# A change to a kernel

A Trainium2 kernel in Tile. Each change is traced through the code before it is run; then its result is given, and at the end why.

## The inputs

From the reference program:

~~~python
D_MODEL = 1024
BATCH = 1
SEQ = 512
DEPTH = 1
D_MIX = D_MODEL
D_RNN = D_MIX // 2
RNN_BLOCKS = 8
RNN_BW = D_RNN // RNN_BLOCKS
CONV_W = 4
RG_C = 8.0
D_ATT = D_MIX - D_RNN
HEAD_DIM = 64
N_HEADS = D_ATT // HEAD_DIM
Q_BLOCK = 128
D_FF = 2816
N_IN = 2 * D_RNN + 3 * D_ATT
EPS = 1e-6
kernel_name = "hybrid_rglru_stickbreaking_macaron"
_drawn_inputs = setup_inputs
def setup_inputs(seed: int = 0) -> dict:
    key = jax.random.key(seed)
    ks = jax.random.split(key, 24)
    f32 = jnp.float32
    def nrm(k, shape, scale):
        return jax.random.normal(k, shape, f32) * scale
    def gain(k, n):
        return 1.0 + 0.02 * jax.random.normal(k, (DEPTH, n), f32)
    a_base = jax.random.uniform(ks[13], (DEPTH, D_RNN), f32, 0.9, 0.999)
    s = a_base ** (1.0 / RG_C)
    rg_lambda = jnp.log(s) - jnp.log1p(-s)
    return {
        "x": nrm(ks[0], (BATCH, SEQ, D_MODEL), 1.0),
        "ffn1_norm": gain(ks[1], D_MODEL),
        "ffn1_w_gate": nrm(ks[2], (DEPTH, D_MODEL, D_FF), D_MODEL ** -0.5),
        "ffn1_w_up": nrm(ks[3], (DEPTH, D_MODEL, D_FF), D_MODEL ** -0.5),
        "ffn1_w_down": nrm(ks[4], (DEPTH, D_FF, D_MODEL), D_FF ** -0.5),
        "mix_norm": gain(ks[5], D_MODEL),
        "w_in": nrm(ks[6], (DEPTH, D_MODEL, N_IN), D_MODEL ** -0.5),
        "conv_w": nrm(ks[7], (DEPTH, CONV_W, D_RNN), CONV_W ** -0.5),
        "conv_b": nrm(ks[8], (DEPTH, D_RNN), 0.01),
        "rg_w_a": nrm(ks[9], (DEPTH, RNN_BLOCKS, RNN_BW, RNN_BW), RNN_BW ** -0.5),
        "rg_b_a": nrm(ks[10], (DEPTH, D_RNN), 0.01),
        "rg_w_x": nrm(ks[11], (DEPTH, RNN_BLOCKS, RNN_BW, RNN_BW), RNN_BW ** -0.5),
        "rg_b_x": nrm(ks[12], (DEPTH, D_RNN), 0.01),
        "rg_lambda": rg_lambda,
        "q_norm": gain(ks[14], HEAD_DIM),
        "k_norm": gain(ks[15], HEAD_DIM),
        "rnn_out_norm": gain(ks[16], D_RNN),
        "attn_out_norm": gain(ks[17], D_ATT),
        "w_out": nrm(ks[18], (DEPTH, D_MIX, D_MODEL), D_MIX ** -0.5),
        "ffn2_norm": gain(ks[19], D_MODEL),
        "ffn2_w_gate": nrm(ks[20], (DEPTH, D_MODEL, D_FF), D_MODEL ** -0.5),
        "ffn2_w_up": nrm(ks[21], (DEPTH, D_MODEL, D_FF), D_MODEL ** -0.5),
        "ffn2_w_down": nrm(ks[22], (DEPTH, D_FF, D_MODEL), D_FF ** -0.5),
    }
def setup_inputs(seed=0):
    import zlib
    import numpy as np
    out = dict(_drawn_inputs(seed))
    spreads = {}
    factors = {'ffn1_norm': 5.355,
     'mix_norm': 2.892,
     'rg_b_a': 64.0,
     'rg_b_x': 64.0,
     'q_norm': 8.0,
     'k_norm': 8.0,
     'rnn_out_norm': 133.124,
     'attn_out_norm': 137.052,
     'ffn2_norm': 30.559,
     'conv_b': 6.765}
    for name, (base, spread) in spreads.items():
        noise = np.random.default_rng([zlib.crc32(name.encode()), seed]).standard_normal(out[name].shape)
        drawn = base * np.exp(spread * noise) if base else spread * noise
        out[name] = __import__('jax').numpy.asarray(drawn.astype(out[name].dtype))
    for name, factor in factors.items():
        out[name] = (out[name] * factor).astype(out[name].dtype)
    return out
~~~

## The kernel

This version passes the check below. Parts that the changes do not touch are left out, as marked.

~~~python
from contextlib import ExitStack, nullcontext
import concourse.bass as bass
import concourse.tile as tile
from concourse import mybir
from concourse.masks import make_identity
from concourse._compat import with_exitstack
F32 = mybir.dt.float32
F32R = mybir.dt.float32r
BF16 = mybir.dt.bfloat16
AF = mybir.ActivationFunctionType
ALU = mybir.AluOpType
PSUM = bass.MemoryType.PSUM
P = 128
T = 512
D = 1024
KD = D // P
DFF = 2816
NF = DFF // P
DR = 512
NJ = DR // P
NB = T // P
HD = 64
NH = 8
EPS = 1e-6
RG_C = 8.0
PLAIN = 6
CHUNKS = [6, 6, 6, 4]
TH = T // 2
BETWEEN = (0, 2, 4, 6, 8, 10, 11, 12)
WARM = 9
STEPS = "ZFZFZWZFWZWFZWZPWZFWZWZPWZFWZWPWFCWFPCCSCR"
C_G1, C_GM, C_G2 = 0, 8, 16
C_CW, C_CB, C_BA, C_BX, C_LAM = 24, 40, 44, 48, 52
C_RN, C_AN, C_QN, C_KN = 56, 60, 64, 65
NVEC = 66
# ... lines 36 to 52 left out
):
    nc = tc.nc
    const = ctx.enter_context(tc.tile_pool(name="const", bufs=1))
    wpool = ctx.enter_context(tc.tile_pool(name="wpool", bufs=3))
    xpool = ctx.enter_context(tc.tile_pool(name="xpool", bufs=1))
    stat = ctx.enter_context(tc.tile_pool(name="stat", bufs=2))
    banks = {}
    def psum(name, **tags):
        if banks:
            banks.pop("stack").close()
        banks["stack"] = ExitStack()
        banks["pool"] = banks["stack"].enter_context(
            tc.tile_pool(name=f"ps_{name}", bufs=1, space=PSUM, reuse_waits="tile")
        )
        banks["tags"] = tags
    def f32(ap):
        return ap.bitcast(F32)
    def bank(name, tag="b"):
        return banks["pool"].tile([P, T], F32, tag=tag, name=name, bufs=banks["tags"][tag])
    mhalf = const.tile([P, 8], F32, tag="mhalf", name="mhalf")
    nc.vector.memset(mhalf, -0.5)
    vec = const.tile([P, NVEC], F32, tag="vec", name="vec")
    nc.scalar.dma_start(vec, vecs)
    warm = const.tile([P, 8], F32, tag="warm", name="warm")
    nc.scalar.activation(warm, mhalf, AF.Sigmoid)
    ones = const.tile([P, P], F32, tag="ones", name="ones")
    nc.vector.memset(ones, 1.0)
    ident = const.tile([P, P], F32, tag="ident", name="ident")
    make_identity(nc, ident)
    fut = const.tile([P, P], F32, tag="fut", name="fut")
# ... lines 83 to 87 left out
    for src, n in ((ident, "ident_b"), (fut, "fut_b")):
        t = const.tile([P, 2, P], BF16, tag=n, name=n)
        for half in range(2):
            for to in range(2):
                nc.vector.tensor_copy(t[to * HD : (to + 1) * HD, half, :], src[half * HD : (half + 1) * HD, :])
        halves_b.append(t)
    ident_b, fut_b = halves_b
    x = [xpool.tile([P, T], F32, tag=f"x{k}", name=f"x{k}") for k in range(KD)]
    def weights(src, name, n=KD * P, rows=1):
        raw = wpool.tile([P, n], F32, tag="wr", name=f"r_{name}")
        nc.sync.dma_start(raw if rows == 1 else raw.rearrange("p (k m) -> p k m", k=rows), src)
        return parts(raw, name, n)
    def parts(raw, name, n):
        hi = wpool.tile([P, n], F32R, tag="wh", name=f"h_{name}", bufs=4)
        nc.scalar.copy(hi, raw)
        lo = wpool.tile([P, n], F32R, tag="wl", name=f"l_{name}", bufs=4)
        nc.vector.tensor_sub(lo, raw, f32(hi))
        return hi, lo
    def weights_early(*args):
        with tc.high_priority(offset=200):
            return weights(*args)
    def mm3(out_, wh, wl, ah, al, start, stop):
        nc.tensor.matmul(out_, wh, ah, start=start, stop=False)
        nc.tensor.matmul(out_, wh, al, start=False, stop=False)
        return nc.tensor.matmul(out_, wl, ah, start=False, stop=stop)
    class Normed:
        def __init__(self, name):
            self.name = name
            self.h, self.l = {}, {}
            self.acc = None
        def add(self, xk, gain, j):
            n = self.name
            h = xpool.tile([P, T], F32R, tag="xh", name=f"xh_{n}{j}", bufs=8)
            high = nc.scalar.activation(h, xk, AF.Copy, scale=gain)
            l = xpool.tile([P, T], F32R, tag="xl", name=f"xl_{n}{j}", bufs=8)
            nc.vector.scalar_tensor_tensor(
                l, xk, gain, f32(h), op0=ALU.mult, op1=ALU.subtract
            )
            self.h[j], self.l[j] = h, l
            return high
        def square(self, xk, j, engine=None):
            n = self.name
            if self.acc is None:
                self.acc = stat.tile([P, T], F32, tag="sqa", name=f"sqa_{n}", bufs=1)
                nc.scalar.activation(self.acc, xk, AF.Square)
            else:
                sq = stat.tile([P, T], F32, tag="sq", name=f"sq_{n}{j}")
                nc.scalar.activation(sq, xk, AF.Square)
                (engine or nc.gpsimd).tensor_add(self.acc, self.acc, sq)
        def rsqrt(self, dim, tag="y"):
            n = self.name
            pt = self.pt = bank(f"pst_{n}", tag)
            for b in range(NB):
                self.summed = nc.tensor.matmul(
                    pt[:, b : b + 1],
                    self.acc[:, b * P : (b + 1) * P],
                    ones[:, 0:1],
                    start=True,
                    stop=True,
                )
            m = stat.tile([P, NB], F32, tag="m", name=f"m_{n}")
            nc.vector.tensor_scalar(
                m, pt[:, 0:NB], 1.0 / dim, EPS, op0=ALU.mult, op1=ALU.add
            )
            r = stat.tile([P, NB], F32, tag="r", name=f"r_{n}")
            nc.gpsimd.tensor_tensor(r, m, mhalf[:, 0:NB], op=ALU.pow)
            self.r = r
        def spread(self, same=False):
            n, r = self.name, self.r
            pt = self.pt if same else bank(f"psr_{n}", "y")
            for b in range(NB):
                self.spreading = nc.tensor.transpose(
                    pt[:, b * P : (b + 1) * P], r[:, b : b + 1].to_broadcast([P, P]), ident
                )
            rb = stat.tile([P, T], F32, tag="rb", name=f"rb_{n}", bufs=1)
            nc.scalar.copy(rb, pt)
            self.rb = rb
    B11, B21, B22, T1, T2, T3, T4 = range(7)
    def ffn(name, xn, wg, wu, wd, first, done):
        def products(f, between=None, tag="b"):
            n = f"{name}{f}"
            c = f % 2 * KD * P
            gh, gl = weights(wg[f // 2][:, c : c + KD * P], f"g{n}")
            uh, ul = weights(wu[f // 2][:, c : c + KD * P], f"u{n}")
            pg, pu = (bank(f"{p}{n}", tag) for p in ("pg", "pu"))
            each = ((pg, gh, gl), (pu, uh, ul))
            order = [(e, k) for e in each for k in range(KD)]
            if f == 0:
                order = [(e, k) for k in range(KD) for e in each]
            for i, ((pt, wh, wl), k) in enumerate(order):
                s = slice(k * P, (k + 1) * P)
                mm3(pt, wh[:, s], wl[:, s], xn.h[k], xn.l[k], k == 0, k == KD - 1)
                if between and i == KD - 1:
                    between()
            return pg, pu
        if first:
            ahead = first()
            ahead.append(products(len(ahead), tag="y"))
        else:
            ahead = [products(0), products(1)]
            xn.rsqrt(D)
            ahead.append(products(len(ahead), xn.spread, "y"))
        rb = xn.rb
        with tc.tile_pool(name=f"ffn_{name}", bufs=1, reuse_waits="tile") as fp:
            def flat(ap):
                return ap.rearrange("p c t -> p (c t)")
            def pair_tiles(p):
                n = f"{name}{p}"
                g = fp.tile([P, 4, TH], F32, tag="g", name=f"gg{n}", bufs=2)
                u = fp.tile([P, 4, TH], F32, tag="u", name=f"uu{n}")
                return g, u
            def split(u, p, i):
                n = f"{name}{p}"
                h = fp.tile([P, 2, T], F32R, tag=f"hh{i}", name=f"hh{n}")
                l = fp.tile([P, 2, T], F32R, tag=f"hl{i}", name=f"hl{n}")
                for t in range(2):
                    src = flat(u[:, 2 * t : 2 * t + 2, :])
                    nc.scalar.copy(h[:, t, :], src)
                    nc.vector.tensor_sub(l[:, t, :], src, f32(h[:, t, :]))
                return [(h[:, t, :], l[:, t, :]) for t in range(2)]
            def plain(p, i):
                g, u = pair_tiles(p)
                for t in range(2):
                    f = 2 * p + t
                    if f == len(ahead):
                        ahead.append(products(f))
                    gg, uu = flat(g[:, 2 * t : 2 * t + 2, :]), flat(u[:, 2 * t : 2 * t + 2, :])
                    pg, pu = ahead[f]
                    nc.vector.tensor_mul(gg, pg, rb)
                    nc.scalar.activation(gg, gg, AF.Silu)
                    nc.vector.tensor_mul(uu, pu, rb)
                    last = nc.vector.tensor_mul(uu, uu, gg)
                    if f < PLAIN - 2:
                        plain.last = last
                return split(u, p, i)
            held = {}
            def operands():
                extra = [6]
                def tiles(n):
                    if extra[0]:
                        extra[0] -= 1
                        i = extra[0]
                        return [fp.tile([P, 2, TH], F32R, tag=f"x{c}{i}", name=f"x{c}_{n}") for c in "hl"]
                    return [
                        xpool.tile([P, 2, TH], F32R, tag=f"x{c}", name=f"x{c}_{n}", bufs=8) for c in "hl"
                    ]
                for k in range(KD // 2):
                    n = f"s{name}{k}"
                    b = fp.tile([P, 8, TH], F32, tag="b", name=f"b{n}")
                    for kk, o in ((2 * k, b[:, 0:2, :][:, ::-1, :]), (2 * k + 1, b[:, 2:4, :])):
                        h, l = (f32(p[kk]).rearrange("p (c t) -> p c t", c=2) for p in (xn.h, xn.l))
                        nc.vector.tensor_add(o, h, l)
                        nc.vector.tensor_mul(o, o, rb.rearrange("p (c t) -> p c t", c=2))
                    nc.vector.tensor_sub(
                        b[:, 4:8:2, :], b[:, 1:4:2, :], b[:, 0:1, :].to_broadcast([P, 2, TH])
                    )
                    for o, t, m in ((5, 4, 3), (7, 5, 2)):
                        nc.vector.scalar_tensor_tensor(
                            b[:, o, :], b[:, t, :], -1.0, b[:, m, :], op0=ALU.mult, op1=ALU.subtract
                        )
                    for s in (B11, B22, T2, T4):
                        if s == T4 and k % 2:
                            h, l, o = *operands.last, 1
                        else:
                            h, l = tiles(f"{n}_{s}")
                            o = 0
                        w = 1 if s == T4 else 2
                        if w == 1:
                            operands.last = h, l
                        src = b[:, s + 1 : s + 1 + w, :]
                        nc.scalar.copy(h[:, o : o + w, :], src)
                        nc.vector.tensor_sub(l[:, o : o + w, :], src, f32(h[:, o : o + w, :]))
                        for i in range(w):
                            held[k, s + i] = h[:, o + i, :], l[:, o + i, :]
            def matrix(w, c, p):
                n = f"{c}{name}{p}"
                q = 4 * P
                raw = fp.tile([P, 4, q], F32, tag="raw", name=f"r{n}", bufs=3)
                nc.sync.dma_start(raw, w[p].rearrange("p (s w) -> p s w", s=4))
                sums = fp.tile([P, 3, q], F32, tag="sums", name=f"s{n}", bufs=2)
                with tc.issue_after(plain.last.ins):
                    nc.vector.tensor_add(sums[:, 1, :], raw[:, 2, :], raw[:, 0, :])
                s1 = raw[:, 0, :]
                nc.vector.tensor_add(s1, s1, raw[:, 1, :])
                nc.vector.tensor_add(sums[:, 0, :], raw[:, 2, :], s1)
                nc.vector.tensor_add(sums[:, 2, :], raw[:, 3, :], sums[:, 0, :])
                groups = [
                    [raw[:, 2:4, :]],
                    [sums[:, 0:1, :], raw[:, 0:1, :]],
                    [sums[:, 1:3, :]],
                    [raw[:, 1:2, :]],
                ]
                ws = []
                def get(group):
                    if group < len(ws):
                        return ws[group]
                    width = sum(a.shape[1] for a in groups[group]) * q
                    hi = wpool.tile([P, width], F32R, tag="wh", name=f"h_{n}{group}", bufs=4)
                    lo = wpool.tile([P, width], F32R, tag="wl", name=f"l_{n}{group}", bufs=4)
                    o = 0
                    for a in groups[group]:
                        a = flat(a)
                        to = slice(o, o + a.shape[1])
                        nc.scalar.copy(hi[:, to], a)
                        nc.vector.tensor_sub(lo[:, to], a, f32(hi[:, to]))
                        o += a.shape[1]
                    ws.append((hi, lo))
                    return hi, lo
                px, py = (bank(f"p{i}{n}", "b")[:, :TH] for i in "xy")
                def product(pt, group, half, b, start):
                    wh, wl = get(group)
                    for k in range(KD // 2):
                        s = slice((half * 4 + k) * P, (half * 4 + k + 1) * P)
                        bh, bl = held[k, b]
                        for i, (l, r) in enumerate(((wh, bh), (wh, bl), (wl, bh))):
                            nc.tensor.matmul(
                                pt, l[:, s], r, start=start and k == 0 and i == 0,
                                stop=k == KD // 2 - 1 and i == 2, skip_group_check=True,
                            )
                return [
                    (px, 0, 0, B11, True), (py, 0, 1, B21, True),
                    (px, 1, 0, T2, False), (py, 1, 1, T1, True),
                    (px, 2, 0, T3, False), (py, 2, 1, B22, False),
                    (px, 3, 0, T4, False),
                ], product
            def fast(p, i, between):
                g, u = pair_tiles(p)
                def keep(o, c):
                    def after(pt):
                        nc.scalar.copy(o[:, c, :], pt)
                    return after
                def add(o, c):
                    def after(pt):
                        nc.vector.tensor_add(o[:, c, :], pt, o[:, c, :])
                    return after
                def last_gate(pt):
                    nc.scalar.activation(g[:, 2, :], pt, AF.Silu, scale=-1.0)
                both = {}
                for c, w, o, end in (("g", wg, g, last_gate), ("u", wu, u, keep(u, 2))):
                    after = [keep(o, 0), add(o, 0), keep(o, 1), keep(o, 3), add(o, 3), add(o, 1), end]
                    steps, product = matrix(w, c, p)
                    both[c] = [(product, *z) for z in zip(steps, after)]
                between = iter(between)
                for z, c in enumerate("g0 g1 u0 u1 g2 g3 u2 u3 g4 g5 u4 g6 u5 u6".split()):
                    if z in BETWEEN:
                        next(between, lambda: None)()
                    product, step, after = both[c[0]][int(c[1])]
                    product(*step)
                    after(step[0])
                    if c == "g5":
                        nc.scalar.activation(flat(g[:, 0:2, :]), flat(g[:, 0:2, :]), AF.Silu)
                        nc.scalar.activation(g[:, 3, :], g[:, 3, :], AF.Silu, scale=-1.0)
                nc.vector.tensor_mul(u[:, 0:2, :], u[:, 0:2, :], g[:, 0:2, :])
                nc.vector.scalar_tensor_tensor(
                    u[:, 2:4, :], u[:, 2:4, :], -1.0, g[:, 2:4, :], op0=ALU.mult, op1=ALU.mult
                )
                return split(u, p, i)
            def down(f0, nf, hs):
                last = f0 + nf == NF
                two = None
                def block(k):
                    nonlocal two
                    n = f"{name}{f0}_{k}"
                    per = 2 if last else 1
                    if k % per == 0:
                        src = wd[k : k + per, :, f0 * P : (f0 + nf) * P].rearrange("k p m -> p k m")
                        two = weights(src, f"d{n}", per * nf * P, per)
                    wh, wl = (w[:, k % per * nf * P : (k % per + 1) * nf * P] for w in two)
                    cuts = (0, 3 * P, T) if last and done is None and k == KD - 1 else (0, T)
                    for t0, t1 in zip(cuts, cuts[1:]):
                        t = slice(t0, t1)
                        pt = bank(f"pd{n}_{t0}", "y")
                        for i in range(nf):
                            s = slice(i * P, (i + 1) * P)
                            mm3(pt[:, t], wh[:, s], wl[:, s], hs[i][0][:, t], hs[i][1][:, t], i == 0, i == nf - 1)
                        nc.vector.scalar_tensor_tensor(
                            x[k][:, t], pt[:, t], 0.5, x[k][:, t], op0=ALU.mult, op1=ALU.add
                        )
                        if last and done is None:
                            nc.sync.dma_start(out[:, k, t], x[k][:, t])
                    if last and done is not None:
                        done(k)
                return [lambda k=k: block(k) for k in range(KD)]
            f0, rest = 0, []
            for nf in CHUNKS:
                hs = []
                for i in range(nf // 2):
                    p = f0 // 2 + i
                    hs += plain(p, i) if 2 * p < PLAIN else fast(p, i, rest)
                    rest = []
                rest = down(f0, nf, hs)
                f0 += nf
                if f0 <= PLAIN or f0 == NF:
                    for step in rest:
                        step()
                    rest = []
                if f0 == PLAIN:
                    operands()
    psum("ffn_a", b=4, y=4)
    pt = bank("warm")
    for _ in range(WARM):
        nc.tensor.matmul(pt[:, :P], ones, ones, start=True, stop=True)
    n1 = Normed("a")
    def first_products():
        with tc.tile_pool(name="first", bufs=1, reuse_waits="tile") as fi:
            ws = [(w, f) for f in range(3) for w in (wg1, wu1)]
            raw, hi, lo, pts = [], [], [], []
            last = None
            for i in range(len(ws)):
                raw.append(fi.tile([P, KD * P], F32, tag=f"wr{i}", name=f"first_r{i}"))
                hi.append(fi.tile([P, KD * P], F32R, tag=f"wh{i}", name=f"first_h{i}"))
                lo.append(fi.tile([P, KD * P], F32R, tag=f"wl{i}", name=f"first_l{i}"))
                pts.append(bank(f"first_p{i}", "by"[i // 4]))
            for kk in range(KD // 2):
                s = slice(2 * kk * P, (2 * kk + 2) * P)
                nc.sync.dma_start(x[2 * kk], xT[:, 2 * kk, :])
                for i, (w, f) in enumerate(ws):
                    nc.sync.dma_start(raw[i][:, s], w[f // 2][:, f % 2 * KD * P :][:, s])
                nc.sync.dma_start(x[2 * kk + 1], xT[:, 2 * kk + 1, :])
            for kk in range(KD // 2):
                s = slice(2 * kk * P, (2 * kk + 2) * P)
                ks = (2 * kk, 2 * kk + 1)
                for k in ks:
                    n1.add(x[k], vec[:, C_G1 + k : C_G1 + k + 1], k)
                    if k == ks[0]:
                        for i in range(len(ws)):
                            if i == 0 or kk == 0 and i % 2 == 0:
                                nc.vector.tensor_copy(hi[i][:, s], raw[i][:, s])
                            else:
                                copied = nc.scalar.copy(hi[i][:, s], raw[i][:, s])
                                last = copied if kk == 1 else last
                        for i in range(len(ws)):
                            nc.vector.tensor_sub(lo[i][:, s], raw[i][:, s], f32(hi[i][:, s]))
                if kk == KD // 2 - 2:
                    with tc.issue_after(last.ins):
                        for k in range(KD):
                            n1.square(x[k], k, nc.vector)
                for k in ks:
# ... lines 426 to 428 left out
                    for wp, xp in ((hi, n1.h), (hi, n1.l), (lo, n1.h)):
                        if k == KD - 1 and wp is lo:
                            n1.spread()
                        for i in range(len(ws)):
                            nc.tensor.matmul(
                                pts[i],
                                wp[i][:, s],
                                xp[k],
                                start=k == 0 and wp is hi and xp is n1.h,
                                stop=k == KD - 1 and wp is lo,
                            )
        return [(pts[i], pts[i + 1]) for i in range(0, len(ws), 2)]
    nm = Normed("m")
    def into(norm, c, squares=True):
        def done(k):
            done.last = norm.add(x[k], vec[:, c + k : c + k + 1], k)
            if squares:
                norm.square(x[k], k)
        return done
# ... lines 448 to 450 left out
    mp = mix.enter_context(tc.tile_pool(name="mix", bufs=2, reuse_waits="tile"))
    lam = vec[:, C_LAM : C_LAM + NJ]
    sm = [mp.tile([P, NJ], F32, tag=f"lam{i}", name=f"lam{i}", bufs=1) for i in range(5)]
    nc.scalar.activation(sm[0], lam, AF.Abs)
    nc.scalar.activation(sm[0], sm[0], AF.Sigmoid, scale=-1.0)
    nc.vector.tensor_scalar(sm[1], sm[0], -1.0, 2.0, op0=ALU.mult, op1=ALU.add)
    nc.vector.reciprocal(sm[1], sm[1])
    nc.vector.tensor_mul(sm[1], sm[1], sm[0])
    nc.vector.tensor_mul(sm[2], sm[1], sm[1])
    nc.vector.tensor_scalar(sm[3], sm[2], 1.0 / 17, 1.0 / 15, op0=ALU.mult, op1=ALU.add)
    for d in (13, 11, 9, 7, 5, 3, 1):
        nc.vector.tensor_mul(sm[3], sm[3], sm[2])
        nc.vector.tensor_scalar_add(sm[3], sm[3], 1.0 / d)
    nc.vector.tensor_mul(sm[3], sm[3], sm[1])
    nc.vector.tensor_scalar(sm[4], lam, -1.0, 0.0, op0=ALU.mult, op1=ALU.max)
    nc.vector.scalar_tensor_tensor(sm[4], sm[3], 2.0, sm[4], op0=ALU.mult, op1=ALU.add)
    half_c = mp.tile([P, NJ], F32, tag="half_c", name="half_c", bufs=1)
    nc.vector.tensor_scalar_mul(half_c, sm[4], RG_C / 2)
    neg_c = mp.tile([P, NJ], F32, tag="neg_c", name="neg_c", bufs=1)
    nc.vector.tensor_scalar_mul(neg_c, sm[4], -RG_C)
    gq = mp.tile([P, 1], F32, tag="gq", name="gq", bufs=1)
    nc.vector.tensor_scalar_mul(gq, vec[:, C_QN : C_QN + 1], HD**-0.5)
    gk = vec[:, C_KN : C_KN + 1]
    def weights_gate():
        raw = wpool.tile([P, NJ * P], F32, tag="wr", name="gate_r")
        nc.sync.dma_start(raw, w_gate)
        hi = rp.tile([P, NJ * P], F32R, tag="gate_h", name="gate_h", bufs=1)
        nc.scalar.copy(hi, raw)
        lo = rp.tile([P, NJ * P], F32R, tag="gate_l", name="gate_l", bufs=1)
        nc.vector.tensor_sub(lo, raw, f32(hi))
        return hi, lo
    def v1(c):
        return vec[:, c : c + 1]
    rnn = ExitStack()
    rp = rnn.enter_context(tc.tile_pool(name="rnn", bufs=1, reuse_waits="tile"))
    tau = rp.tile([P, NJ, T], F32, tag="tau", name="tau")
    dec = rp.tile([P, NJ, T], F32, tag="dec", name="dec")
    ix, gel, conv, box = [], [], [], {}
    def project(j, between=None):
        ws = [weights_early(w_rg[c], f"{n}{j}") for c, n in ((j, "xr"), (NJ + j, "ga"))]
        pts = [bank(f"p{n}{j}", "y" if (j, n) == (0, "ga") else "b") for n in ("xr", "ga")]
        order = [(i, k) for i in range(2) for k in range(KD)]
        if j == 0:
            order = [(i, k) for k in range(KD) for i in range(2)]
        for i, k in order:
            s = slice(k * P, (k + 1) * P)
            (wh, wl), ks = ws[i], [kk for ii, kk in order if ii == i]
            mm3(pts[i], wh[:, s], wl[:, s], nm.h[k], nm.l[k], k == ks[0], k == ks[-1])
            if between and (i, k) == order[KD - 1]:
                between()
        return pts
    def convolve(j, pr, pg):
        xr = rp.tile([P, T + 3], F32, tag="xr", name=f"xr{j}")
        nc.vector.memset(xr[:, 0:3], 0.0)
        nc.vector.tensor_mul(xr[:, 3:], pr, nm.rb)
        g = rp.tile([P, T], F32, tag=f"gel{j}", name=f"gel{j}")
        nc.vector.tensor_mul(g, pg, nm.rb)
        xc = rp.tile([P, T], F32, tag="xc", name=f"xc{j}", bufs=2)
        nc.gpsimd.tensor_scalar(
            xc, xr[:, 3:], v1(C_CW + 3 * NJ + j), v1(C_CB + j), op0=ALU.mult, op1=ALU.add
        )
        for w in range(3):
            nc.vector.scalar_tensor_tensor(
                xc, xr[:, w : w + T], v1(C_CW + w * NJ + j), xc, op0=ALU.mult, op1=ALU.add
            )
        xch = rp.tile([P, T], F32R, tag="xch", name=f"xch{j}", bufs=2)
        nc.scalar.copy(xch, xc)
        xcl = rp.tile([P, T], F32R, tag="xcl", name=f"xcl{j}", bufs=2)
        nc.vector.tensor_sub(xcl, xc, f32(xch))
        conv.append((xc, xch, xcl))
        g2 = rp.tile([P, T], F32, tag="g2", name=f"g2{j}")
        nc.scalar.activation(g2, g, AF.Square)
        k0 = 2.0 * (2.0 / 3.141592653589793) ** 0.5
        engine = nc.vector if j == NJ - 1 else nc.gpsimd
        engine.tensor_scalar(g2, g2, k0 * 0.044715, k0, op0=ALU.mult, op1=ALU.add)
        engine.tensor_mul(g2, g2, g)
        box["gelu"] = nc.scalar.activation(g2, g2, AF.Sigmoid)
        nc.gpsimd.tensor_mul(g, g, g2)
        gel.append(g)
    def gate(j, after=None):
        xc, xch, xcl = conv[j]
        s = slice(j * P, (j + 1) * P)
        pts = [bank(f"pa{j}_{half}", "y") for half in range(2)]
        halves = [slice(half * HD, (half + 1) * HD) for half in range(2)]
        with tc.issue_after(after.ins) if after else nullcontext():
            for n, (w, y) in enumerate(((gate_h, xch), (gate_h, xcl), (gate_l, xch))):
                for pt, rows in zip(pts, halves):
                    box["gated"] = nc.tensor.matmul(pt, w[rows, s], y[rows, :], start=n == 0, stop=n == 2)
        i = rp.tile([P, T], F32, tag=f"ix{j}", name=f"ix{j}")
        for pt, own, other in zip(pts, halves, halves[::-1]):
# ... lines 541 to 544 left out
        with tc.issue_after(box["gelu"].ins):
            box["tanh"] = nc.scalar.activation(tau[:, j, :], dec[:, j, :], AF.Tanh, scale=half_c[:, j : j + 1])
        nc.gpsimd.tensor_mul(i, i, xc)
        ix.append(i)
    yrh, yrl = [], []
    yn = Normed("r")
    def recur():
        with tc.issue_after(box["tanh"].ins):
            for j in range(NJ):
                last = nc.scalar.activation(dec[:, j, :], dec[:, j, :], AF.Exp, scale=neg_c[:, j : j + 1])
        with tc.issue_after(last.ins):
            for j in range(NJ):
# ... lines 557 to 559 left out
        for j in range(NJ):
            nc.vector.tensor_mul(ix[j], ix[j], tau[:, j, :])
            nc.vector.scalar_tensor_tensor(
                ix[j], dec[:, j, :], 1.0, ix[j], op0=ALU.add, op1=ALU.mult
            )
            nc.vector.tensor_tensor_scan(
                tau[:, j, :], dec[:, j, :], ix[j], 0.0, op0=ALU.mult, op1=ALU.add
            )
            nc.vector.tensor_mul(gel[j], gel[j], tau[:, j, :])
            yn.square(gel[j], j, nc.vector)
    def rnn_out():
        yn.spread(same=True)
        for j in range(NJ):
            nc.vector.tensor_mul(gel[j], gel[j], yn.rb)
            h = xpool.tile([P, T], F32R, tag="xh", name=f"yrh{j}", bufs=8)
            nc.scalar.activation(h, gel[j], AF.Copy, scale=v1(C_RN + j))
            l = xpool.tile([P, T], F32R, tag="xl", name=f"yrl{j}", bufs=8)
            nc.vector.scalar_tensor_tensor(
                l, gel[j], v1(C_RN + j), f32(h), op0=ALU.mult, op1=ALU.subtract
            )
            yrh.append(h)
            yrl.append(l)
    def weights_out(k, c, n):
        src = w_out[k : k + n, :, c * DR : (c + 1) * DR].rearrange("k p m -> p k m")
        wh, wl = weights_early(src, f"o{c}_{k}", n * DR, n)
        return [[p[:, i * DR : (i + 1) * DR] for p in (wh, wl)] for i in range(n)]
    qkT = {}
    for n in "qk":
        for p in "hl":
            qkT[n + p] = mp.tile([P, NJ, T], F32R, tag=f"{n}T{p}", name=f"{n}T{p}", bufs=1)
    v = []
    def project_qkv(c, n, between):
        pts = [bank(f"p{n}{b}", "y" if n == "v" and b > 1 else "b") for b in range(NB)]
        done, after = 0, None
        for kk in range(KD // 2):
            wh, wl = (weights if n == "v" and kk == 0 else weights_early)(w_qkv[c, kk], f"{n}{kk}")
            ks = (2 * kk, 2 * kk + 1)
            order = [(k, b) for k in ks for b in range(NB)]
            if kk == KD // 2 - 1 or n == "v" and kk == 0:
                order = [(k, b) for b in range(NB) for k in ks]
            for k, b in order:
                t = slice(b * P, (b + 1) * P)
                s = slice((k % 2) * DR, (k % 2 + 1) * DR)
                with tc.issue_after(after.ins) if after else nullcontext():
                    last = mm3(pts[b], nm.h[k][:, t], nm.l[k][:, t], wh[:, s], wl[:, s], k == 0, k == KD - 1)
                done += 1
                if done in between:
                    after = between[done](last) or after
        return pts
    def heads(ap):
        return ap.rearrange("p (h d) -> p h d", h=NH)
    def norm_heads(n, pts):
        nats = []
        for b in range(NB):
            rb = nm.r[:, b : b + 1]
            sq = rp.tile([P, DR], F32, tag="nsq", name=f"nsq{n}{b}", bufs=1)
            nc.scalar.activation(sq, pts[b], AF.Square, scale=rb)
            m = stat.tile([P, NH], F32, tag="m8", name=f"m8{n}{b}")
            nc.vector.tensor_reduce(m, heads(sq), axis=mybir.AxisListType.X, op=ALU.add)
            nc.vector.tensor_scalar(m, m, 1.0 / HD, EPS, op0=ALU.mult, op1=ALU.add)
            r = stat.tile([P, NH], F32, tag="r8", name=f"r8{n}{b}")
            nc.gpsimd.tensor_tensor(r, m, mhalf, op=ALU.pow)
            tag, bufs = ("nat", 3) if n == "q" else (("xch", "xcl")[b % 2], 2)
            nat = rp.tile([P, DR], F32, tag=tag, name=f"nat{n}{b}", bufs=bufs)
            nc.vector.scalar_tensor_tensor(
# ... lines 625 to 632 left out
        return nats
    def turn(n, nats, blocks=range(NB), after=None):
        for b in blocks:
            nat = nats[b]
            pt = bank(f"pt{n}{b}")
            with tc.issue_after(after.ins) if after else nullcontext():
                for j in range(NJ):
                    s = slice(j * P, (j + 1) * P)
                    last = nc.tensor.transpose(pt[:, s], nat[:, s], ident)
            gain = gq if n == "q" else gk
            dh = qkT[n + "h"][:, :, b * P : (b + 1) * P]
            dl = qkT[n + "l"][:, :, b * P : (b + 1) * P]
            src = pt.rearrange("p (j t) -> p j t", j=NJ)
            nc.scalar.activation(dh, src, AF.Copy, scale=gain)
            nc.vector.scalar_tensor_tensor(
                dl, src, gain, f32(dh), op0=ALU.mult, op1=ALU.subtract
            )
        return last
# ... lines 651 to 663 left out
    def gate_and_recur(last):
        gate(3, last)
        recur()
        return box["gated"]
# ... lines 668 to 681 left out
    for b in range(NB):
        rb = nm.r[:, b : b + 1]
        v.append(mp.tile([P, DR], F32, tag=f"v{b}", name=f"v{b}", bufs=1))
        nc.scalar.activation(v[b], pv[b], AF.Copy, scale=rb)
    rnn.close()
    psum("att", z=4, w=2, o=1, y=1)
    def weigh_out(pt, ws, yh, yl, js):
        wh, wl = ws
        for j in js:
            s = slice(j * P, (j + 1) * P)
            last = mm3(pt, wh[:, s], wl[:, s], yh[j], yl[j], j == 0, j == NJ - 1)
        return last
    W = 3 * P
    with tc.tile_pool(name="att", bufs=2, reuse_waits="tile") as ap:
# ... lines 696 to 698 left out
        for qbs in ((3,), (2,), (1, 0)):
            w = sum(qb + 1 for qb in qbs) * P
            m = ap.tile([P, 2 * w], F32, tag=f"m{qbs[0]}", name=f"marks{qbs[0]}", bufs=1)
# ... lines 702 to 709 left out
        last = []
        def step():
            return tc.issue_after(last[-1].ins) if last else nullcontext()
        def weigh(qbs, pair):
            pzs = [bank(f"pz{qbs[0]}_{h}", "z") for h in pair]
# ... lines 715 to 744 left out
            s = ap.tile([P, 2, col], F32, tag="s", name=f"s{u}")
            be = ap.tile([P, 2, col], F32, tag="be", name=f"be{u}", bufs=3)
            rest = ap.tile([P, 2, col], F32, tag="rest", name=f"rest{u}", bufs=1)
# ... lines 748 to 764 left out
        def turn_weights(qbs, be, ws):
            nb = sum(qb + 1 for qb in qbs)
            pws = [bank(f"pw{qbs[0]}_{i}", "w") for i in range(2)]
            for i, (pw, wt) in enumerate(zip(pws, ws)):
# ... lines 769 to 775 left out
                for qb in qbs:
# ... lines 777 to 782 left out
                    c += n
        def attend(pair, py, ws):
            for b in range(NB):
                with step():
                    for i, h in enumerate(pair):
                        both = nc.tensor.matmul(
                            py[i * HD : (i + 1) * HD, b * P :],
                            v[b][:, h * HD : (h + 1) * HD],
                            ws[i][:, b * W + b * P : b * W + T],
                            start=b == 0,
                            stop=b == NB - 1,
                        )
                last.append(both)
        def take(j, py):
            gain = v1(C_AN + j)
            h = xpool.tile([P, T], F32R, tag="xh", name=f"yah{j}", bufs=8)
            nc.scalar.activation(h, py, AF.Copy, scale=gain)
            l = xpool.tile([P, T], F32R, tag="xl", name=f"yal{j}", bufs=8)
            na.square(py, j, nc.vector)
            nc.vector.scalar_tensor_tensor(l, py, gain, f32(h), op0=ALU.mult, op1=ALU.subtract)
            yah.append(h)
            yal.append(l)
# ... lines 805 to 808 left out
        def next_weights(c):
            if not pending[c]:
                pending[c].extend(weights_out((len(out_r), len(begun))[c], c, 2))
            return pending[c].pop(0)
        def begin(tag):
            w = next_weights(1)
            pt = bank(f"po1_{len(begun)}", tag)
            with step():
                last.append(weigh_out(pt, w, yah, yal, range(NJ - 1)))
            begun.append((pt, w))
        for what in STEPS:
            if what == "Z":
                scored.append(weigh(*units[len(scored)]))
            elif what == "W":
                qbs, pair = units[turned]
                if pair not in ws:
                    ws[pair] = [ap.tile([P, 4 * W + P], F32, tag="wt", name=f"wt{h}", bufs=4) for h in pair]
                turn_weights(qbs, scored[turned], ws[pair])
                turned += 1
            elif what == "F":
# ... lines 829 to 834 left out
                out_r.append(ap.tile([P, T], F32, tag="yo", name=f"yr{k}", bufs=2))
# ... lines 836 to 854 left out
        for k in range(KD):
# ... lines 856 to 860 left out
            tmp = ap.tile([P, T], F32, tag="yo", name=f"yo{k}", bufs=2)
# ... lines 862 to 871 left out
_INS = [
    "xT", "vecs", "wg1", "wu1", "wd1", "w_rg", "w_qkv", "w_gate", "w_out", "wg2", "wu2", "wd2",
]
def _layout(x, ffn1_norm, ffn1_w_gate, ffn1_w_up, ffn1_w_down, mix_norm, w_in,
# ... lines 876 to 879 left out
    def cols(v):
        return np.asarray(v).reshape(-1, P).T
    def by_block(w):
        k, n = w.shape
        return w.reshape(k // P, P, n // P, P).transpose(2, 1, 0, 3).reshape(n // P, P, k)
    def by_pairs(w):
        o = by_block(w).reshape(NF, P, KD, P)
        o = np.concatenate([o[:, :, 0::2], o[:, :, 1::2]], axis=2).reshape(NF, P, KD * P)
        o = np.concatenate([o[1::2], o[0::2]], axis=2)
        b = by_block(w)
        o[: PLAIN // 2] = np.concatenate([b[0:PLAIN:2], b[1:PLAIN:2]], axis=2)
        return o
    w = np.asarray(w_in)[0]
    qkv = w[:, 2 * DR :].reshape(KD // 2, 2, P, 3, DR).transpose(3, 0, 2, 1, 4)
    def gates(a, x):
        a, x = np.asarray(a)[0], np.asarray(x)[0]
        o = np.empty((P, NJ, P), a.dtype)
        for n in range(2 * NJ):
            r = (n % 2) * HD
            o[r : r + HD, n // 2, r : r + HD] = a[n]
            o[r : r + HD, n // 2, HD - r : 2 * HD - r] = x[n]
        return o.reshape(P, NJ * P)
    def swapped(v):
        return np.asarray(v).reshape(-1, 2, HD)[:, ::-1].reshape(-1)
    vecs = np.concatenate(
        [
# ... lines 906 to 908 left out
            cols(np.tile(np.asarray(q_norm[0]), 2)), cols(np.tile(np.asarray(k_norm[0]), 2)),
# ... lines 910 to 927 left out
def kernel(**inputs):
# ... lines 929 to 934 left out
    for name in _INS:
        a = laid[name]
        arrays[f"in_{name}"] = a
        args.append(nc.dram_tensor(f"in_{name}", a.shape, mybir.dt.from_np(a.dtype), kind="ExternalInput").ap())
    args.append(nc.dram_tensor("out_yT", (P, KD, T), F32, kind="ExternalOutput").ap())
# ... lines 940 to 945 left out
~~~

## The check

Each version is built for the chip and then run in the instruction-level simulator with its race detector on. The run must end, and the outputs must be finite and agree with the reference within bounds. A version can fail by a data race, a semaphore race, a deadlock, NaN or inf, wrong values, a read of memory that it has not written, or a refusal by the build. The simulator fills memory that was never written with NaN and refuses most reads of bytes that still belong to an earlier tile. Tile gives a tile its slot at its first write; tiles of one tag take their slots in the order in which the code first writes them, while other ready work may be reordered; a deadlock over slots is found when the kernel is built.

## Change 1, to the kernel above

~~~diff
--- before.py
+++ after.py
@@ -193,17 +193,18 @@
                 return ap.rearrange("p c t -> p (c t)")
             def pair_tiles(p):
                 n = f"{name}{p}"
-                g = fp.tile([P, 4, TH], F32, tag="g", name=f"gg{n}", bufs=2)
-                u = fp.tile([P, 4, TH], F32, tag="u", name=f"uu{n}")
-                return g, u
+                g = fp.tile([P, 4, TH], F32, tag="g", name=f"gg{n}")
+                u = fp.tile([P, 4, 2, TH], F32, tag="o", name=f"uu{n}", bufs=2)
+                return g, u.rearrange("p a b t -> p (a b) t")[:, :4, :]
             def split(u, p, i):
                 n = f"{name}{p}"
                 h = fp.tile([P, 2, T], F32R, tag=f"hh{i}", name=f"hh{n}")
                 l = fp.tile([P, 2, T], F32R, tag=f"hl{i}", name=f"hl{n}")
                 for t in range(2):
-                    src = flat(u[:, 2 * t : 2 * t + 2, :])
-                    nc.scalar.copy(h[:, t, :], src)
-                    nc.vector.tensor_sub(l[:, t, :], src, f32(h[:, t, :]))
+                    src = u[:, 2 * t : 2 * t + 2, :]
+                    ht, lt = (o[:, t, :].rearrange("p (c t) -> p c t", c=2) for o in (h, l))
+                    nc.scalar.copy(ht, src)
+                    nc.vector.tensor_sub(lt, src, f32(ht))
                 return [(h[:, t, :], l[:, t, :]) for t in range(2)]
             def plain(p, i):
                 g, u = pair_tiles(p)
@@ -226,14 +227,14 @@
                 def tiles(n):
                     if extra[0]:
                         extra[0] -= 1
-                        i = extra[0]
-                        return [fp.tile([P, 2, TH], F32R, tag=f"x{c}{i}", name=f"x{c}_{n}") for c in "hl"]
+                        both = fp.tile([P, 2, 2, TH], F32R, tag=f"xb{extra[0]}", name=f"xb_{n}")
+                        return [both[:, 0], both[:, 1]], both
                     return [
                         xpool.tile([P, 2, TH], F32R, tag=f"x{c}", name=f"x{c}_{n}", bufs=8) for c in "hl"
-                    ]
+                    ], None
                 for k in range(KD // 2):
                     n = f"s{name}{k}"
-                    b = fp.tile([P, 8, TH], F32, tag="b", name=f"b{n}")
+                    b = fp.tile([P, 8, TH], F32, tag="raw", name=f"b{n}", bufs=3)
                     for kk, o in ((2 * k, b[:, 0:2, :][:, ::-1, :]), (2 * k + 1, b[:, 2:4, :])):
                         h, l = (f32(p[kk]).rearrange("p (c t) -> p c t", c=2) for p in (xn.h, xn.l))
                         nc.vector.tensor_add(o, h, l)
@@ -246,19 +247,24 @@
                             b[:, o, :], b[:, t, :], -1.0, b[:, m, :], op0=ALU.mult, op1=ALU.subtract
                         )
                     for s in (B11, B22, T2, T4):
+                        w = 1 if s == T4 else 2
                         if s == T4 and k % 2:
-                            h, l, o = *operands.last, 1
+                            to, both = operands.last, None
                         else:
-                            h, l = tiles(f"{n}_{s}")
-                            o = 0
-                        w = 1 if s == T4 else 2
-                        if w == 1:
-                            operands.last = h, l
+                            to, both = tiles(f"{n}_{s}")
                         src = b[:, s + 1 : s + 1 + w, :]
-                        nc.scalar.copy(h[:, o : o + w, :], src)
-                        nc.vector.tensor_sub(l[:, o : o + w, :], src, f32(h[:, o : o + w, :]))
+                        if both is None or w == 1:
+                            moves = [(to[i], src[:, i, :]) for i in range(w)]
+                            moves = [(o[:, 0, :], o[:, 1, :], z) for o, z in moves]
+                        else:
+                            moves = [(both[:, :, 0, :], both[:, :, 1, :], src)]
+                        for h, l, z in moves:
+                            nc.scalar.copy(h, z)
+                            nc.vector.tensor_sub(l, z, f32(h))
                         for i in range(w):
-                            held[k, s + i] = h[:, o + i, :], l[:, o + i, :]
+                            held[k, s + i] = to[i]
+                        if s == T4:
+                            operands.last = to[1:]
             def matrix(w, c, p):
                 n = f"{c}{name}{p}"
                 q = 4 * P
@@ -293,16 +299,16 @@
                         o += a.shape[1]
                     ws.append((hi, lo))
                     return hi, lo
-                px, py = (bank(f"p{i}{n}", "b")[:, :TH] for i in "xy")
+                px, py = (bank(f"p{i}{n}", "b") for i in "xy")
                 def product(pt, group, half, b, start):
                     wh, wl = get(group)
                     for k in range(KD // 2):
                         s = slice((half * 4 + k) * P, (half * 4 + k + 1) * P)
-                        bh, bl = held[k, b]
-                        for i, (l, r) in enumerate(((wh, bh), (wh, bl), (wl, bh))):
+                        for i, (l, r) in enumerate(((wh, held[k, b]), (wl, held[k, b][:, 0, :]))):
+                            r = r if i else flat(r)
                             nc.tensor.matmul(
-                                pt, l[:, s], r, start=start and k == 0 and i == 0,
-                                stop=k == KD // 2 - 1 and i == 2, skip_group_check=True,
+                                pt[:, : r.shape[1]], l[:, s], r, start=start and k == 0 and i == 0,
+                                stop=k == KD // 2 - 1 and i == 1, skip_group_check=True,
                             )
                 return [
                     (px, 0, 0, B11, True), (py, 0, 1, B21, True),
@@ -311,20 +317,21 @@
                     (px, 3, 0, T4, False),
                 ], product
             def fast(p, i, between):
-                g, u = pair_tiles(p)
+                n = f"{name}{p}"
+                og, ou = (fp.tile([P, 4, 2, TH], F32, tag="o", name=f"o{c}{n}", bufs=2) for c in "gu")
+                g = fp.tile([P, 4, TH], F32, tag="g", name=f"gg{n}")
+                u = ou[:, :, 0, :]
                 def keep(o, c):
                     def after(pt):
-                        nc.scalar.copy(o[:, c, :], pt)
+                        nc.scalar.copy(flat(o[:, c]), pt)
                     return after
                 def add(o, c):
                     def after(pt):
-                        nc.vector.tensor_add(o[:, c, :], pt, o[:, c, :])
+                        nc.vector.tensor_add(flat(o[:, c]), pt, flat(o[:, c]))
                     return after
-                def last_gate(pt):
-                    nc.scalar.activation(g[:, 2, :], pt, AF.Silu, scale=-1.0)
                 both = {}
-                for c, w, o, end in (("g", wg, g, last_gate), ("u", wu, u, keep(u, 2))):
-                    after = [keep(o, 0), add(o, 0), keep(o, 1), keep(o, 3), add(o, 3), add(o, 1), end]
+                for c, w, o in (("g", wg, og), ("u", wu, ou)):
+                    after = [keep(o, 0), add(o, 0), keep(o, 1), keep(o, 3), add(o, 3), add(o, 1), keep(o, 2)]
                     steps, product = matrix(w, c, p)
                     both[c] = [(product, *z) for z in zip(steps, after)]
                 between = iter(between)
@@ -334,9 +341,12 @@
                     product, step, after = both[c[0]][int(c[1])]
                     product(*step)
                     after(step[0])
-                    if c == "g5":
-                        nc.scalar.activation(flat(g[:, 0:2, :]), flat(g[:, 0:2, :]), AF.Silu)
-                        nc.scalar.activation(g[:, 3, :], g[:, 3, :], AF.Silu, scale=-1.0)
+                    if c == "g6":
+                        nc.vector.tensor_add(g, og[:, :, 0, :], og[:, :, 1, :])
+                        for first_c, sign in ((0, 1.0), (2, -1.0)):
+                            half = flat(g[:, first_c : first_c + 2, :])
+                            nc.scalar.activation(half, half, AF.Silu, scale=sign)
+                nc.vector.tensor_add(u, u, ou[:, :, 1, :])
                 nc.vector.tensor_mul(u[:, 0:2, :], u[:, 0:2, :], g[:, 0:2, :])
                 nc.vector.scalar_tensor_tensor(
                     u[:, 2:4, :], u[:, 2:4, :], -1.0, g[:, 2:4, :], op0=ALU.mult, op1=ALU.mult
~~~

### Trace

1. Hunks in order.
- `pair_tiles`: `g` drops to one buffer. Plain `u` becomes the first half of a `[P, 4, 2, TH]` tile of new tag "o", two buffers.
- `split`: `u` is read as `[P, 2, TH]`, and `h`, `l` are viewed the same way.
- `tiles`: six fp tiles "xb0".."xb5" of `[P, 2, 2, TH]` replace twelve. `b` moves from tag "b" to tag "raw".
- The operand loop: each held operand now has its high and low parts side by side.
- `product`: `px`, `py` are whole banks. One 512-column matmul with `wh` replaces two, and a 256-column one uses `wl`.
- `fast`: `og`, `ou` from "o" hold both halves. `keep` and `add` work on 512 columns, the halves are summed later, and Silu moves after g6.

2. Space, per partition. Before: `g` 2 × 4 KiB, `u` 4 KiB, `b` 8 KiB, twelve x tiles of 2 KiB, which is 8 + 4 + 8 + 24 = 44 KiB. After: `g` 4 KiB, "o" 2 × (4·2·256·4 = 8192 B) = 16 KiB, six "xb" of 4 KiB = 24 KiB, also 44 KiB. `b` is 8·256·4 = 8192 B and `raw` is 4·512·4 = 8192 B, so the slots of "raw" do not grow. The total is unchanged.

3. Does the operand layout match what `product` reads? For a fresh fp tile, `return [both[:, 0], both[:, 1]], both` gives one `[P, 2, TH]` view per operand. `(both[:, :, 0, :], both[:, :, 1, :], src)` writes part 0 with the high and part 1 with the low of both operands, shapes `[P, 2, 256]` throughout. For xpool tiles `both` is None, and `(o[:, 0, :], o[:, 1, :], z)` does the same one operand at a time: the tile tagged "xh" now holds operand s complete and "xl" holds s + 1. `held[k, s + i] = to[i]` agrees in both cases.

4. T4 by hand. k = 0: w = 1, fresh tile (the last of four for that k), `moves` has only `to[0]`; `held[0, 6] = to[0]`, and `operands.last = to[1:]` has one entry. k = 1: `to` is that one entry, `both` None, so `to[0]` is the second half; `last` becomes an empty list. k = 2 draws afresh, and k = 3 uses its second half. Nothing indexes the empty list. Every held half is written before it is read.

5. Do the xpool tiles overwrite norm operands still needed? Draws are 4, 3, 4, 3 for k = 0..3, in all 14. Six come from fp, so k = 1's T2 takes xpool position 0, k = 2 positions 1 to 4, and k = 3 positions 5 to 7. At each k, `b` has already read `xn.h[2k]` and `xn.h[2k+1]`: position 4 is drawn when k = 2 has read 4 and 5, position 7 when k = 3 has read 6 and 7. The plain products reading those tiles are earlier in the code. These releases close without a cycle.

6. Tag "raw" shared by `b` and the matrices. `operands()` runs once, when `f0 == PLAIN`, before the first `fast`. First writes are therefore b0..b3, then raw g3, raw u3, and so on. b3 waits for one of the three earlier `b` tiles, whose readers are the copies and subtractions of earlier k. A raw DMA waits for those as well; none of them depends on a matrix, only on plain products and their weights, loaded earlier. It costs prefetch, not progress.

7. The matmul. For i = 0, `r = flat(r)` turns `[P, 2, 256]` into `[P, 512]`. The pairs are contiguous in "xb" and xpool alike. The output is `pt[:, : 512]`: 2048 bytes, one bank, within the limit the Trainium skill gives for one matmul. For i = 1, `held[k, b][:, 0, :]` is `[P, 256]` and the output is the left half. Left: wh·bh + wl·bh; right: wh·bl. Their sum is the old three-term product.

8. Could the start flag lose the right half? `start and k == 0 and i == 0` sits on the 512-column matmul. The Trainium skill states that the first flag clears the bits of the whole bank over the quadrants written, then the output overwrites; here the whole bank is also the output, so both halves begin fresh. The following `wl` matmul adds on the left, and k = 1..3 add on both. `py` restarts at T1, after step 1's `add(o, 0)` has read it; Tile orders the read before the write. `stop` now lands only on the left half, but that flag has no effect on accumulation, and the call keeps `skip_group_check=True`.

9. The chain on `og`. g0 keep 0 (B11), g1 add 0 (B21), g2 keep 1 (B11 + T2), g3 keep 3 (T1), g4 add 3 (`px` with T3), g5 add 1 (T1 + B22), g6 keep 2 (`px` with T4). All are copies and additions, hence linear; both halves travel alike. `flat(o[:, c])` is a contiguous 512 and `pt` is the full bank. Each addition has one PSUM input, which VectorE allows.

10. The gate. At g6, `after(step[0])` runs before `if c == "g6"`, so `og` chunks 0, 1, 3, 2 are all written. `tensor_add(g, ...)` writes all of `g`, then Silu is applied with 1.0 on chunks 0:2 and -1.0 on 2:4. The old code used -1.0 on chunk 3 and in `last_gate` on chunk 2. Signs agree.

11. The up side. u6 keeps chunk 2 before `tensor_add(u, u, ou[:, :, 1, :])`, so every byte of `ou` is written. In place, same index and same stride, with the second input disjoint. The products follow unchanged. `split` reads the strided `u[:, 2t:2t+2, :]` with matching 3-D views and returns `h[:, t, :]` as before. In plain pairs `u` is chunks 0..3 of a merged view, contiguous, so `flat(u[...])` still works; the unused second half is not read.

12. Can "o" deadlock? First writes run: plain u0, u1, u2, then og3, ou3, og4, ou4, to ou10. og4 can take og3's slot after the g6 addition. ou4 waits until `split` of pair 3 has read ou3. That split depends on pair 3's own steps and on the previous readers of "hh0", the first chunk's down, issued before `operands()`. At p = 6, `rest` holds eight blocks and BETWEEN has eight entries up to z = 12, so all are issued before `split(6)`. Likewise at p = 9. A slot wait thus always points at earlier work.

13. The single `g`. Plain p + 1 writes `g` only after the last multiplication of p. `fast` writes it after g6, and the previous pair's two final multiplications release it. Nothing in that release waits on the newer pair. Weight tags and their `get` order are untouched, as are the four "b" banks per pair.

14. Left-out lines in `first_products` and the rest are untouched by these names. The riskiest access is the right half of the accumulating banks, closed by `start` being on the 512-column matmul; next is the two-slot "o" tag, closed by the order in step 12. No fault was followed to a failure, so the forecast is that the version runs and agrees with the reference.

Verdict before the run: it passes the check (chance of passing: 88 in 100).

### Result

The version passed the check.

## Why change 1 passed

A near version deadlocked:

~~~text
DeadlockException: Deadlock detected!
Tile hha4_1368 (needed by I-1370, InstTensorCopy from kernel.py::206) is waiting for a slot of tag 'hh2' of pool 'ffn_a' (bufs=1); all of that tag's slots are held by hha3_1173.
Tile rua7_1984 (needed by I-1985, InstDMACopy from kernel.py::271) is waiting for a slot of tag 'raw' of pool 'ffn_a' (bufs=3); all of that tag's slots are held by rga6_1572, rga7_1975, rua6_1581.
Tile sga7_1977 (needed by I-1978, InstTensorTensor from kernel.py::274) is waiting for a slot of tag 'sums' of pool 'ffn_a' (bufs=2); all of that tag's slots are held by sga6_1574, sua6_1583.
[cut]
~~~

From that version to this one:

~~~diff
--- before.py
+++ after.py
@@ -264,5 +264,6 @@
                         for i in range(w):
                             held[k, s + i] = to[i]
-                        operands.last = to[1:]
+                        if s == T4:
+                            operands.last = to[1:]
             def matrix(w, c, p):
                 n = f"{c}{name}{p}"
@@ -343,6 +344,6 @@
                     if c == "g6":
                         nc.vector.tensor_add(g, og[:, :, 0, :], og[:, :, 1, :])
-                        for i, sign in ((0, 1.0), (2, -1.0)):
-                            half = flat(g[:, i : i + 2, :])
+                        for first_c, sign in ((0, 1.0), (2, -1.0)):
+                            half = flat(g[:, first_c : first_c + 2, :])
                             nc.scalar.activation(half, half, AF.Silu, scale=sign)
                 nc.vector.tensor_add(u, u, ou[:, :, 1, :])
~~~

The easiest place to break was the argument `i` of `fast(p, i, between)`. It is used only at the end, in `return split(u, p, i)`, where it picks the tags `hh{i}` and `hl{i}`, each with one slot. The new gate loop runs before that, in the same function. Here it reads `for first_c, sign in ((0, 1.0), (2, -1.0))`, so `i` still holds 0, 1, 2 for pairs 3, 4, 5.

The near version wrote `for i, sign in ((0, 1.0), (2, -1.0))`. By Python's scoping the loop leaves `i` at 2, so every fast pair splits into `hh2`. The message shows it: `hha4` waits for tag `hh2`, held by `hha3`. Without the rebinding, pair 3 would use `hh0` and pair 4 `hh1`.

`hha3` is read by the second chunk's down blocks, which `rest` passes to pair 6, after pair 4's split in the code. Each of those eight blocks also reads pair 4's tiles, so none can finish before `hha4` is written; the unfinished ones keep their "y" banks, of which there are four, so the later blocks never read `hha3`, and the slot never frees. The waits of `rua7` for "raw" and `sga7` for "sums" are likely consequences: those slots are held by pair 6 and 7 tiles queued behind the stuck pair.

The deciding rule comes from the code (the rebinding and the one-slot tags) and is confirmed by the message. The other differing line, `operands.last = to[1:]`, takes no slot of `hh2`. Without `if s == T4` it would have written T4 of each odd k over the operand held for T3, but the build stopped first, so the message says nothing of it. The near version gave no program.

On a chip. No chip run of this version is shown, and a pass in the simulator leaves that open.

The trace in hindsight. Step 12 came nearest: it follows the slots of "o" and `hh0` and counts eight down blocks against eight BETWEEN entries, which recounts correctly. It takes pair 3's tag as "hh0" without checking that `i` survives the gate loop; step 10 reads that loop only for signs, so the line that mattered was never named. The pass settles, for the checker, the doubts on the right half of the banks (step 8), the shared "raw" tag (step 6) and the single `g` (step 13). Step 14 mentions left-out parts but rests nothing on them.

To carry over. When a change adds a Python loop inside a function whose argument later selects a tile tag, check that the loop variable does not rebind that argument; with one-slot tags, recompute the tag of each pair after the loop.
